# A change to a kernel

A Trainium2 kernel in raw Bass. Each change is traced through the code before it is run; then its result is given, and at the end why.

## The inputs

From the reference program:

~~~python
D_MODEL = 1024
BATCH = 1
SEQ = 512
DEPTH = 1
DEC_BATCH = 1
DEC_SEQ = 32
PAST_LEN = 256
CHUNK = 64
POOL_WIDTH = 512
POOL_GROUPS = 4
POOL_GROUP_DIM = POOL_WIDTH // POOL_GROUPS
POOL_WINDOWS = (2, 4, 8, 16)
POOL_STATE = max(POOL_WINDOWS) - 1
SB_HEADS = 8
SB_HEAD_DIM = 64
SB_WIDTH = SB_HEADS * SB_HEAD_DIM
Q_BLOCK = 128
D_FF = 4 * D_MODEL
PLE_DIM = 256
IN_WIDTH = POOL_WIDTH + 3 * SB_WIDTH + 2 * D_MODEL
EPS = 1e-6
kernel_name = "stickbreak_pool_hybrid_step"
_drawn_inputs = setup_inputs
def setup_inputs(seed: int = 0) -> dict:
    key = jax.random.key(seed)
    ks = jax.random.split(key, 24)
    f32 = jnp.float32
    def nrm(k, shape, scale):
        return jax.random.normal(k, shape, f32) * scale
    return {
        "x_prompt": nrm(ks[0], (BATCH, SEQ, D_MODEL), 1.0),
        "x_sample": nrm(ks[1], (DEC_BATCH, DEC_SEQ, D_MODEL), 1.0),
        "cache_k": nrm(ks[2], (DEPTH, DEC_BATCH, PAST_LEN, SB_HEADS, SB_HEAD_DIM), 1.0),
        "cache_v": nrm(ks[3], (DEPTH, DEC_BATCH, PAST_LEN, SB_HEADS, SB_HEAD_DIM), 1.0),
        "state_pool": nrm(ks[4], (DEPTH, DEC_BATCH, POOL_STATE, POOL_WIDTH), 1.0),
        "p_prompt": nrm(ks[5], (DEPTH, BATCH, SEQ, PLE_DIM), 1.0),
        "p_sample": nrm(ks[6], (DEPTH, DEC_BATCH, DEC_SEQ, PLE_DIM), 1.0),
        "g_mix": 1.0 + nrm(ks[7], (DEPTH, D_MODEL), 0.05),
        "w_in": nrm(ks[8], (DEPTH, D_MODEL, IN_WIDTH), D_MODEL ** -0.5),
        "b_gate": nrm(ks[9], (DEPTH, 2 * D_MODEL), 0.1),
        "w_pool_grp": nrm(ks[10], (DEPTH, POOL_GROUPS, POOL_GROUP_DIM, POOL_GROUP_DIM), POOL_GROUP_DIM ** -0.5),
        "pool_scale": 1.0 + nrm(ks[11], (DEPTH, POOL_WIDTH), 0.1),
        "w_pool_up": nrm(ks[12], (DEPTH, POOL_WIDTH, D_MODEL), POOL_WIDTH ** -0.5),
        "w_sb_up": nrm(ks[13], (DEPTH, SB_WIDTH, D_MODEL), SB_WIDTH ** -0.5),
        "w_out": nrm(ks[14], (DEPTH, D_MODEL, D_MODEL), D_MODEL ** -0.5),
        "g_mlp": 1.0 + nrm(ks[15], (DEPTH, D_MODEL), 0.05),
        "w_up": nrm(ks[16], (DEPTH, D_MODEL, D_FF), D_MODEL ** -0.5),
        "w_down": nrm(ks[17], (DEPTH, D_FF, D_MODEL), D_FF ** -0.5),
        "g_ple": 1.0 + nrm(ks[18], (DEPTH, D_MODEL), 0.05),
        "w_ple_gate": nrm(ks[19], (DEPTH, D_MODEL, D_MODEL), D_MODEL ** -0.5),
        "w_ple_proj": nrm(ks[20], (DEPTH, PLE_DIM, D_MODEL), PLE_DIM ** -0.5),
        "g_final": 1.0 + nrm(ks[21], (D_MODEL,), 0.05),
    }
def setup_inputs(seed=0):
    import zlib
    import numpy as np
    out = dict(_drawn_inputs(seed))
    spreads = {}
    factors = {'b_gate': 2.691, 'g_ple': 23.213}
    for name, (base, spread) in spreads.items():
        noise = np.random.default_rng([zlib.crc32(name.encode()), seed]).standard_normal(out[name].shape)
        drawn = base * np.exp(spread * noise) if base else spread * noise
        out[name] = __import__('jax').numpy.asarray(drawn.astype(out[name].dtype))
    for name, factor in factors.items():
        out[name] = (out[name] * factor).astype(out[name].dtype)
    return out
~~~

## The kernel

This version passes the check below. Parts that the changes do not touch are left out, as marked.

~~~python
from contextlib import ExitStack
import numpy as np
import concourse.bass as bass
from concourse import mybir
ALU = mybir.AluOpType
ACT = mybir.ActivationFunctionType
F32 = mybir.dt.float32
F32R = mybir.dt.float32r
P = 128
D_MODEL = 1024
SEQ = 512
DEC = 32
PAST = 256
TOK = SEQ + DEC
HALF = TOK // 2
HEADS = 8
DH = 64
PAIRS = HEADS * DH // P
# ... lines 19 to 21 left out
D_FF = 4 * D_MODEL
PLE = 256
EPS = 1e-6
KT = D_MODEL // P
QB = SEQ // P
S1_PER = 8
POOL_SQUARES = KT // 2
# ... lines 29 to 31 left out
CHUNKS = D_FF // D_MODEL
# ... lines 33 to 36 left out
W_RING = 4
RAW_RING = 2
AHEAD = W_RING - 1
N_GRP = T_MIX
N_VS = N_GRP + GROUPS + KT // 2
N_POOL = [N_GRP + GROUPS + m + (m >= KT // 2) for m in range(KT)]
N_ATT = N_GRP + GROUPS + KT + 1
# ... lines 44 to 49 stand in the diff
IN_X = (True, False, True, False, True, False, True)
OPENS = (True, True, False, False, False, True, False)
BY_ACT = (True, True, True, False, False, False, False)
UP_GROUPS = 2 * CHUNKS
LOADS = SIDES
ADDED = {"S1": ("A21", "A22"), "S2": ("A11", "S1"), "S3": ("A21", "A11"), "S4": ("A12", "S2")}
QUARTERS = ("A11", "A21", "A22", "A12")
RAW_BUFS = 10
def stage_results():
# ... lines 59 to 72 left out
    seq.append((("stat3",), 0, False))
# ... lines 74 to 95 left out
LOAD = {name: n for n, name in enumerate(STAGED_LOADS)}
# ... lines 97 to 99 left out
    return T_MLP + 16 * CHUNKS + 5 * (g - UP_GROUPS) + QUARTERS.index(what)
def stored_tile(name):
    if name[0] == "down":
        return T_MLP + 16 * name[1] + 8 + name[2]
    if name[0] == "proj":
# ... lines 105 to 110 stand in the diff
ZS = HEADS * DEC
PADW = STATE + SEQ + STATE + DEC
U_PROMPT = STATE
U_STATE = STATE + SEQ
U_SAMPLE = U_STATE + STATE
# ... lines 116 to 126 left out
def results_by(t):
# ... lines 128 to 137 left out
    if t < T_PLE:
        c, j = divmod(t - T_MLP, T_CHUNK)
        return NTH[("up", 2 * c + j // T_UP, j % T_UP) if j < 2 * T_UP else ("down", c, j - 2 * T_UP)] + 1
    g, j = divmod(t - T_PLE, T_UP + 1)
    return NTH[("ple", g, j) if j < T_UP else ("proj", KT // 2 * g + KT // 2 - 1)] + 1
STAGED = stage_results()
NTH = {name: N_OUT + i for i, (name, _, _) in enumerate(STAGED)}
# ... lines 145 to 151 left out
def hybrid_step_kernel(nc, w_tiles, x_t, p_t, ck_t, cv, state_t, w_grp, vecs,
                       y_t, k_t, v_t, pool_t):
    ctx = ExitStack()
    with ctx:
        def sb(name, shape, dt=F32):
            return ctx.enter_context(nc.sbuf_tensor(name, shape, dt))
        def sem(name):
            return ctx.enter_context(nc.semaphore(name))
        xt = sb("xt", [P, KT, TOK])
        rn = sb("rn", [P, TOK])
# ... lines 162 to 167 stand in the diff
        w_lo = sb("w_lo", [P, W_RING, KT, P], F32R)
        b_hi = sb("b_hi", [P, KT * TOK], F32R)
        b_base = nc.sbuf_base - KT * TOK * 4
# ... lines 171 to 177 stand in the diff
        def at(part, name, shape, dt=F32):
            t = nc.alloc_sbuf_tensor_at(name, shape, dt, offset=place[part])
            place[part] += 4 * int(np.prod(shape[1:]))
            return t
        a_hi = at(0, "a_hi", [P, KT * TOK], F32R)
        a_lo = at(0, "a_lo", [P, KT * TOK], F32R)
        gates = at(0, "gates", [P, 2 * KT, TOK])
        upad = at(1, "upad", [P, GROUPS, PADW])
        ysb = at(1, "ysb", [P, PAIRS, TOK])
        ckt = at(1, "ckt", [P, PAIRS, PAST])
        cvn = at(1, "cvn", [P, PAST // P, HEADS * DH])
        mean0 = [at(1, "mean0_hi", [P, TOK], F32R), at(1, "mean0_lo", [P, TOK], F32R)]
# ... lines 190 to 196 stand in the diff
        u_hi = at(0, "u_hi", [P, 7, KT // 2, HALF], F32R)
        u_lo = at(0, "u_lo", [P, 7, KT // 2, HALF], F32R)
        h_of = at(0, "h_of", [P, 2, 2, TOK])
        raw_more = at(1, "raw_more", [P, RAW_BUFS - RAW_RING, D_MODEL])
        assert place[0] == base + MIXER and place[1] <= base + MIXER + ATTEND
        h_two = nc.alloc_sbuf_tensor_at("h_two", [P, 2, 2, TOK], F32, offset=b_base + 4 * TOK * 4)
        psum = ctx.enter_context(nc.psum_tensor("psum", [P, 8, 512], F32))
        g_mix, g_mlp, g_ple, g_fin, bgate, pscale = (
# ... lines 205 to 210 left out
        def result(n):
            s = result_slot(n)
            return psum[:, 2 * s:2 * s + 2, 0:HALF]
        def pair_result(j, i):
            return result(j if isinstance(i, int) and i == 0 else S1_PER + j)
        flat = psum[:, 4:7, :].rearrange("p a c -> p (a c)")
        z_ps = flat[:, 0:Z_COLS]
        o_ps = psum[:, 7, :]
        zs_ps = psum[:, 4, :]
        zs2_ps = psum[0:DEC, 5, 0:ZS]
        os_ps = psum[:, 6, 0:ZS]
        QOF, KOF, VOF, SOF, GOF = 0, TOK, 2 * TOK, 2 * TOK + SEQ, KT * TOK - GROUPS * P
# ... lines 223 to 229 left out
        work_s2 = work[0:DEC, 2 * ZS:3 * ZS]
        vsn = work[0:DEC, 3 * ZS:3 * ZS + HEADS * DH]
        acc = work[:, 0:TOK]
        var = work[:, TOK:2 * TOK]
        parts = h_of[:, :, :, :].rearrange("p f n t -> p (f n t)").rearrange("p (s c) -> p s c", c=HALF)
# ... lines 235 to 240 left out
        def slot(n):
            return psum[:, 2 * slot_of(n):2 * slot_of(n) + 2, 0:HALF]
        def made(g, half, token_half):
            h = h_two if g == UP_GROUPS + 1 else h_of
            return h[:, half, :, token_half * HALF:(token_half + 1) * HALF]
# ... lines 246 to 251 stand in the diff
        vec_in = sem("vec_in")
        grp_in = sem("grp_in")
        past_in = sem("past_in")
        state_in = sem("state_in")
        half_in = [sem("half_in0"), sem("half_in1")]
# ... lines 257 to 271 left out
        full = sem("full")
# ... lines 273 to 277 left out
        sq_done = sem("sq_done")
# ... lines 279 to 281 left out
        log_done = sem("log_done")
        root_done = sem("root_done")
# ... lines 284 to 312 left out
        mix_done = sem("mix_done")
        bhi_done = sem("bhi_done")
        blo_done = sem("blo_done")
        res_done = sem("res_done")
        hhi_done = sem("hhi_done")
        hlo_done = sem("hlo_done")
# ... lines 319 to 325 stand in the diff
            b = raw_at(n)
            return 16 * ((n + RAW_RING) // RAW_BUFS + (T_MLP // RAW_RING - 1 + b if b < RAW_RING else 1))
        def sum_in(what):
            return {"S1": s1_in, "S2": s2_in, "S3": s3_in, "S4": s4_in}[what]
        def source(t):
# ... lines 331 to 349 left out
        def _(sp):
            first = (("w", 0), ("x", 0), ("x", 1), ("w", 1), ("x", 2), ("x", 3), ("x", 4), ("w", 2), ("x", 5),
                     ("x", 6), ("x", 7))
            for what, n in first:
                if what == "x":
                    sp.dma_start(xt[:, n, :], x_t[n, :, :]).then_inc(x_in[n], 16)
                elif n < 2:
                    part = slice(n * D_MODEL // 2, (n + 1) * D_MODEL // 2)
                    sp.dma_start(raw[:, 0, part], w_tiles[0, :, part]).then_inc(half_in[n], 16)
                else:
                    sp.dma_start(raw[:, 1, :], w_tiles[1, :, :]).then_inc(raw_in[1], 16)
            with sp.Fori(1, T_OUT // RAW_RING + 1) as r:
                for s in range(RAW_RING):
                    sp.wait_ge(wlo_done, r * RAW_RING + (s - RAW_RING + 1))
                    sp.dma_start(raw[:, s, :], w_tiles[r * RAW_RING + s, :, :]).then_inc(raw_in[s], 16)
            def wait_free(n):
                if n < RAW_BUFS - RAW_RING:
                    sp.wait_ge(yblo_done, 2)
                elif n < RAW_BUFS:
                    sp.wait_ge(wlo_done, T_MLP - RAW_RING + raw_at(n) + 1)
                else:
                    name = STAGED_LOADS[n - RAW_BUFS]
                    if name[0] == "down":
                        sp.wait_ge(wlo_done, t_down(name[1], name[2]) + 1)
                    elif name[0] == "p":
                        sp.wait_ge(ptlo_done, name[1] + 1)
                    elif name[0] == "proj":
                        sp.wait_ge(wlo_done, t_ple(name[1], T_UP) + 1)
                    else:
                        g, what = name
                        if what in ("S1", "S2"):
                            sp.wait_ge((s2_in if what == "S1" else s4_in)[g % 2], 16 * (g // 2 + 1))
                        sp.wait_ge(wlo_done, t_group(g, SIDES.index(what)) + 1)
            def staged(n):
                name = STAGED_LOADS[n]
                wait_free(n)
                if name[0] == "p":
                    sp.dma_start(raw_buf(n)[:, 0:TOK], p_t[:, name[1], :]).then_inc(raw_in[raw_at(n)], 16)
                else:
                    sp.dma_start(raw_buf(n), w_tiles[stored_tile(name), :, :]).then_inc(raw_in[raw_at(n)], 16)
            for j, t in enumerate(range(T_OUT + RAW_RING, T_MLP)):
                sp.wait_ge(wlo_done, t - RAW_RING + 1)
                sp.dma_start(raw[:, t % RAW_RING, :], w_tiles[t, :, :]).then_inc(raw_in[t % RAW_RING], 16)
                for n in range(2 * j, min(2 * j + 2, RAW_BUFS - RAW_RING)):
# ... lines 394 to 402 stand in the diff
            pool.memset(ident[:, :], 0.0).then_inc(base_made, 1)
            pool.memset(work[:, 0:P], -1.0).then_inc(base_made, 1)
            pool.memset(work[:, P:2 * P], -1.0).then_inc(base_made, 1)
            for n in range(STATE + 1):
                pool.memset(invc[:, n:n + 1], 1.0 / (n + 1)).then_inc(const_made, 1)
# ... lines 408 to 410 left out
            pool.affine_select(out=ident[:, :], in_=ident[:, :], compare_op=ALU.not_equal, fill=1.0,
# ... lines 412 to 414 left out
            pool.tensor_copy(negone[:, :], work[:, P:2 * P]).then_inc(const_made, 1)
            pool_own_count = [0]
            def link(ins):
                pool_own_count[0] += 1
                ins.then_inc(pool_own, 1)
                pool.wait_ge(pool_own, pool_own_count[0])
            pool.wait_ge(const_made, N_CONST)
            for k in range(POOL_SQUARES):
                x, e = xt[:, k, :], ev[:, 1 + k % 2, 0:TOK]
                pool.wait_ge(x_in[k], 16)
                if k == 0:
                    pool.tensor_tensor(acc, x, x, ALU.mult).then_inc(sq_added, 1)
                else:
                    link(pool.tensor_tensor(e, x, x, ALU.mult))
                    pool.wait_ge(sq_added, k)
                    pool.tensor_tensor(acc, acc, e, ALU.add).then_inc(sq_added, 1)
            def window_sums(g):
                pool.wait_ge(taken, 4 + g * S1_PER)
# ... lines 433 to 444 left out
            def window_mean(g, src):
# ... lines 446 to 449 left out
                link(pool.tensor_tensor(early, early, invc[:, 0:w], ALU.mult))
# ... lines 451 to 453 left out
            def mask_diagonals(done):
                for b in range(QB):
# ... lines 456 to 470 left out
            for ready, done in ((sp_done, spm_done), (prob_done, pm_done)):
                pool.wait_ge(ready, HEADS + 1)
                pool.affine_select(out=new, in_=new, compare_op=ALU.is_gt, fill=0.0,
                                   base=0, pattern=[[0, HEADS], [1, DEC]], channel_multiplier=-1).then_inc(done, 1)
            def second_part(g, what):
# ... lines 476 to 481 left out
                pool.wait_ge(raw_in[raw_at(n)], raw_count(n))
                pool.dma_start(raw_buf(n), src, accum_op=ALU.add).then_inc(sum_in(what)[g % 2], 16)
            for c in range(CHUNKS):
                for g, what in ((0, "S1"), (0, "S2"), (1, "S1"), (0, "S4"), (0, "S3"), (1, "S2"), (1, "S3"), (1, "S4")):
                    second_part(2 * c + g, what)
# ... lines 487 to 492 stand in the diff
            def split(t, i=0, per=0, left=None):
                if left is None:
                    left = results_by(t - W_RING)
                s = t % W_RING
                act.wait_ge(raw_in[t % RAW_RING], 16 * (t // RAW_RING + t % RAW_RING) + i * (16 * per // RAW_RING))
                if left is not None:
                    act.wait_ge(full, left + i * per)
                act.activation(w_hi[:, s, :, :].rearrange("p k c -> p (k c)"), raw[:, t % RAW_RING, :],
                               ACT.Copy).then_inc(whi_done, 1)
            def hi(t):
                src, landed = source(t)
                act.wait_ge(*landed)
                act.wait_ge(full, results_by(t - W_RING))
                act.activation(w_hi[:, t % W_RING, :, :].rearrange("p k c -> p (k c)"), src, ACT.Copy)\
# ... lines 507 to 512 left out
            def input_hi(k, g):
                act.activation(cols(a_hi, k), xt[:, k, :], ACT.Copy, scale=g[:, k:k + 1]).then_inc(xhi_done, 1)
            def square(k, n0, m=None):
                if k >= 2:
                    act.wait_ge(sq_added, n0 + k - 1)
                act.activation(ev[:, 1 + k % 2, 0:TOK], xt[:, k if m is None else m, :], ACT.Square)\
                   .then_inc(sq_done, 1)
            def root(nth):
                act.activation(ev[:, 1, 0:TOK], var, ACT.Ln).then_inc(log_done, 1)
                act.wait_ge(log_done, nth)
                act.activation(ev[:, 1, 0:TOK], ev[:, 1, 0:TOK], ACT.Exp, scale=-0.5).then_inc(root_done, 1)
            def tables(name):
                act.preload_act_table_set(name)
            def half(n, done):
                part = slice(n * D_MODEL // 2, (n + 1) * D_MODEL // 2)
                act.wait_ge(half_in[n], 16)
                act.activation(w_hi[:, 0, :, :].rearrange("p k c -> p (k c)")[:, part], raw[:, 0, part],
                               ACT.Copy).then_inc(done, 1)
# ... lines 531 to 540 left out
            act.dma_start(ev[:, 0, 0:GROUPS * P], w_grp).then_inc(grp_in, 16)
# ... lines 542 to 547 left out
            act.activation(b_hi[:, GOF:GOF + GROUPS * P], ev[:, 0, 0:GROUPS * P], ACT.Copy).then_inc(ghi_done, 1)
# ... lines 549 to 551 left out
            def chain(hh, i):
# ... lines 553 to 556 left out
                act.activation(work[:, :], work[:, :], ACT.Exp, scale=-1.0).then_inc(act_own, 1)
                act.wait_ge(act_own, 2 * g + 2)
                act.activation(work[:, :], work[:, :], ACT.Ln, bias=1.0).then_inc(ln_done, 1)
            def stick_hi(hh, i):
                g = 2 * i + hh
                act.wait_ge(spm_done, g * QB + QB)
                act.activation(b_hi[:, SOF:SOF + Z_COLS], work[:, :], ACT.Copy).then_inc(shi_done, 1)
            def prob(hh, i):
                g = 2 * i + hh
                act.wait_ge(c_done, g + 1)
                act.activation(work[:, :], z_ps, ACT.Exp).then_inc(prob_done, 1)
            def prob_hi(hh, i):
                g = 2 * i + hh
                act.wait_ge(pm_done, g * QB + QB)
                act.activation(b_hi[:, SOF:SOF + Z_COLS], work[:, :], ACT.Copy).then_inc(phi_done, 1)
            def mean_hi(g):
# ... lines 573 to 575 left out
                act.activation(out[:, SEQ:TOK], upad[:, g, U_SAMPLE:PADW], ACT.Copy).then_inc(mhi_done, 1)
# ... lines 577 to 579 left out
            def pair(i):
                first = isinstance(i, int) and i == 0
# ... lines 582 to 584 left out
                act.wait_ge(taken, 1 + i * S1_PER)
                act.activation(b_hi[:, QOF:QOF + TOK], ev[:, 0, 0:TOK], ACT.Copy).then_inc(qkhi_done, 1)
                split(AHEAD + 1, i, S1_PER, 1)
                act.wait_ge(taken, 2 + i * S1_PER)
                act.activation(b_hi[:, KOF:KOF + TOK], ev[:, 1, 0:TOK], ACT.Copy).then_inc(qkhi_done, 1)
                act.dma_start(k_t[i, :, :], ev[:, 1, 0:TOK]).then_inc(kv_out[0], 16)
# ... lines 591 to 598 left out
                act.wait_ge(taken, 3 + i * S1_PER)
                act.dma_start(v_t[i, :, :], ev[:, 2, 0:TOK]).then_inc(kv_out[1], 16)
                act.wait_ge(vt_done, i + 1)
                act.activation(b_hi[:, VOF:VOF + SEQ], o_ps, ACT.Copy).then_inc(vhi_done, 1)
# ... lines 603 to 627 left out
            def group_hi(g):
                act.wait_ge(full, N_GRP + g + 1)
                act.activation(halves(cols(a_hi, PAIRS + g)), result(N_GRP + g), ACT.Copy,
                               scale=pscale[:, g:g + 1]).then_inc(ghi_done, 1)
# ... lines 632 to 640 left out
            act.activation(av[:, :, 0:SEQ], ysb[:, :, 0:SEQ], ACT.Copy).then_inc(ybhi_done, 1)
# ... lines 642 to 646 left out
            act.activation(work_s, work_s, ACT.Exp, scale=-1.0).then_inc(act_own, 1)
            act.activation(work_s2, work_s2, ACT.Exp, scale=-1.0).then_inc(act_own, 1)
            act.wait_ge(act_own, 2 * HEADS + 4)
            act.activation(work_s, work_s, ACT.Ln, bias=1.0).then_inc(act_own, 1)
            act.activation(work_s2, work_s2, ACT.Ln, bias=1.0).then_inc(ln_done, 1)
            split(T_MIX + 3 + AHEAD)
            act.wait_ge(c_done, HEADS + 1)
            act.activation(work_s, zs_ps, ACT.Exp).then_inc(act_own, 1)
            act.activation(work_s2, zs2_ps, ACT.Exp).then_inc(prob_done, 1)
            tables(SIGMOID)
            act.wait_ge(y_done, HEADS + 2)
            act.activation(av[:, :, SEQ:TOK], ysb[:, :, SEQ:TOK], ACT.Copy).then_inc(ybhi_done, 1)
            act.wait_ge(taken, T_MIX)
            for m in range(KT):
                sigmoid(KT + m)
            for m in range(KT):
# ... lines 663 to 665 left out
                act.activation(cols(b_hi, m), gates[:, m, :], ACT.Copy).then_inc(bhi_done, 1)
# ... lines 667 to 691 left out
            act.wait_ge(full, N_OUT)
            act.wait_ge(blo_done, KT)
            ahead(T_OUT)
            for q in range(KT):
                act.wait_ge(taken, N_OUT + q + 1)
                operand_hi(0, q, g_mlp, T_OUT + q)
            def copy_quarter(g, n, s):
                act.wait_ge(full, n + 1)
                half, token_half = {"A11": (0, 0), "S1": (1, 1), "S2": (0, 1)}[SIDES[s]]
                act.activation(made(g, half, token_half), slot(n), ACT.Copy).then_inc(copied, 1)
            def half_made(g, half):
                if half == 0:
                    act.wait_ge(rel_done, 2 * g + 2)
                else:
                    n = NTH[("up" if g < UP_GROUPS else "ple", g % UP_GROUPS, SIDES.index("A22"))]
                    act.wait_ge(taken, taken_count(n))
# ... lines 708 to 713 left out
            def up_group(g):
                for s in range(T_UP):
# ... lines 716 to 727 left out
                    if g == 0 and s == 3:
                        act.wait_ge(taken, taken_count(NTH[("stat1",)]))
                        root(2)
            for c in range(CHUNKS):
# ... lines 732 to 738 left out
                else:
                    act.wait_ge(hlo_done, 2 * UP_GROUPS)
                    for q in range(KT):
                        act.wait_ge(taken, taken_count(NTH[("down", c, q)]))
                        operand_hi(1, q, g_ple, t_down(c, q))
            def embedding_hi(k):
                n = LOAD[("p", k)]
                act.wait_ge(raw_in[raw_at(n)], raw_count(n))
                act.activation(b_hi[:, k * TOK:(k + 1) * TOK], raw_buf(n)[:, 0:TOK], ACT.Copy).then_inc(pt_done, 1)
# ... lines 748 to 751 left out
            for g in range(2):
                for s in range(T_UP):
                    n = NTH[("ple", g, s)]
# ... lines 755 to 757 left out
                    if g == 0 and s == 3:
                        act.wait_ge(taken, taken_count(NTH[("stat2",)]))
                        root(3)
# ... lines 761 to 768 left out
                    if BY_ACT[s]:
                        copy_quarter(UP_GROUPS + g, n, s)
                ahead(t_ple(g, T_UP))
                gate_sigmoid(g, 1)
            tables(LOG_EXP)
            for q in range(KT // 2, KT):
# ... lines 775 to 782 stand in the diff
        @block.tensor
        def _(pe):
            def product(out, hi, lo, rhi, rlo, first, last, check=True):
                pe.matmul(out, hi, rhi, start=first, stop=False, skip_group_check=True)
                pe.matmul(out, hi, rlo, start=False, stop=False, skip_group_check=True)
                return pe.matmul(out, lo, rhi, start=False, stop=last, skip_group_check=True)
            def take(n, i=0, per=0):
                before = result_before(n) if isinstance(i, int) and i == 0 else n - 2
                if before is not None:
                    pe.wait_ge(taken, taken_by(before) + i * per)
            def dense(base, s, ks, acts, ready=None, weights_ready=None, opens=True, closes=True):
                for q, (k, wk) in enumerate(ks):
# ... lines 795 to 799 left out
                    for h in range(2):
                        pe.matmul(base[:, h, :], w_hi[:, s, wk, :], cols(hi, k, h * HALF, (h + 1) * HALF),
                                  start=(opens and q == 0), stop=False, skip_group_check=True)
                    for h in range(2):
                        pe.matmul(base[:, h, :], w_hi[:, s, wk, :], cols(lo, k, h * HALF, (h + 1) * HALF),
                                  start=False, stop=False, skip_group_check=True)
                    for h in range(2):
                        mm = pe.matmul(base[:, h, :], w_lo[:, s, wk, :],
                                       cols(hi, k, h * HALF, (h + 1) * HALF),
                                       start=False, stop=(closes and q == len(ks) - 1), skip_group_check=True)
                return mm
# ... lines 811 to 814 left out
            B = (b_hi, b_lo)
            def tile(j, i):
                weights(j, i, S1_PER)
                take(j, i, S1_PER)
                dense(pair_result(j, i), j % W_RING, ALL, A).then_inc(full, 1)
            def stats(n):
                out = psum[:, 6:8, 0:HALF] if n is None else result(n)
                for h in range(2):
                    mm = pe.matmul(out[:, h, :], negone[:, :].bitcast(F32), acc[:, h * HALF:(h + 1) * HALF],
                                   start=True, stop=True)
                return mm
            def scores(hh, i):
# ... lines 827 to 829 left out
                for b in range(QB):
# ... lines 831 to 833 left out
                    mm = product(z, b_hi[r, keys], b_lo[r, keys], b_hi[r, qs], b_lo[r, qs], b != 3, b != 1)
                mm.then_inc(z_done, 1)
            def sums(hh, i):
                g = 2 * i + hh
                pe.wait_ge(slo_done, g + 1)
                for b in range(QB):
                    for c in range(b, QB):
                        lhs = negtri if c == b else negone
                        z = z_ps[:, Z_OFF[b] + P * (c - b):Z_OFF[b] + Z_LEN[b]]
                        for part in (b_hi, b_lo):
                            mm = pe.matmul(z, lhs[:, :], part[:, SOF + Z_OFF[c]:SOF + Z_OFF[c] + Z_LEN[c]],
                                           start=False, stop=(c == QB - 1), skip_group_check=True)
                mm.then_inc(c_done, 1)
            def outputs(hh, i):
# ... lines 848 to 853 left out
                for b in range(QB):
                    vs = slice(VOF + P * b, VOF + P * (b + 1))
                    ps = slice(SOF + Z_OFF[b], SOF + Z_OFF[b] + Z_LEN[b])
                    mm = product(o_ps[:, P * b:SEQ], b_hi[:, vs], b_lo[:, vs], b_hi[:, ps], b_lo[:, ps],
                                 b == 0, b == QB - 1)
                mm.then_inc(o_done, 1)
            def v_rows(i):
                pe.wait_ge(taken, 3 + i * S1_PER)
                if not (isinstance(i, int) and i == 0):
                    pe.wait_ge(y_done, 2 * i)
                for b in range(QB):
                    mm = pe.transpose(o_ps[:, P * b:P * (b + 1)], ev[:, 2, P * b:P * (b + 1)], ident[:, :])
                mm.then_inc(vt_done, 1)
            def group(g):
# ... lines 868 to 874 left out
                for h in range(2):
                    c = slice(h * HALF, (h + 1) * HALF)
                    mm = product(result(n)[:, h, :], b_hi[:, wg], b_lo[:, wg], hi[:, c], lo[:, c], True, True)
                mm.then_inc(full, 1)
            def pool_part(m):
# ... lines 880 to 882 left out
                dense(result(n), t % W_RING, [(PAIRS + k, m % 2 * 4 + k) for k in range(4)], A,
                      (lambda k: (taken, N_GRP + 1 + k - PAIRS)) if m == 0 else None).then_inc(full, 1)
            def pair(i):
                first = isinstance(i, int) and i == 0
                if first:
                    dense(result(0), 0, ALL, A, lambda k: (xlo_done, k + 1),
                          lambda k: (half_lo_done, 1) if k < KT // 2 else (wlo_done, 1)).then_inc(full, 1)
# ... lines 890 to 899 left out
                if first:
                    pe.wait_ge(var_done, 1)
                    tile(3, i)
                    pe.wait_ge(taken, 4)
# ... lines 904 to 934 left out
            for p in range(PAIRS):
                mm = pe.matmul(zs2_ps[:, p * 2 * DEC:(p + 1) * 2 * DEC], kst[:, p, :], qbd[:, p, :],
                               start=(p == 0), stop=False, skip_group_check=True)
            mm.then_inc(z_done, 1)
            take(N_VS)
            for p in range(PAIRS):
                mm = pe.transpose(psum[0:DEC, 2 * result_slot(N_VS), P * p:P * (p + 1)], vst[:, p, :], ident[:, :])
            mm.then_inc(full, 1)
            pool_part(4)
            pool_part(5)
            pe.wait_ge(spm_done, HEADS * QB + 1)
# ... lines 946 to 952 left out
            pe.matmul(zs2_ps, tri[0:DEC, 0:DEC], work_s2, start=False, stop=True,
                      skip_group_check=True).then_inc(c_done, 1)
            pool_part(6)
            pe.wait_ge(pm_done, HEADS * QB + 1)
            pe.wait_ge(taken, N_VS + 1)
            for p in range(PAIRS):
# ... lines 959 to 963 left out
                mm = pe.matmul(o, vsn[:, P * p:P * (p + 1)], work_s2[:, q], start=False, stop=True,
                               skip_group_check=True)
            mm.then_inc(o_done, 1)
            pool_part(7)
            for m in range(KT):
# ... lines 969 to 973 left out
                dense(result(n), t % W_RING, [(k, m % 2 * 4 + k) for k in range(4)], A).then_inc(full, 1)
# ... lines 975 to 983 left out
            for q in range(KT):
# ... lines 985 to 987 left out
                dense(slot(n), t % W_RING, ALL, B,
                      (lambda k: (blo_done, k + 1)) if q == 0 else None).then_inc(full, 1)
            def product_of(t, n, s, made_by=None):
# ... lines 991 to 993 left out
                for k in range(KT // 2):
                    if made_by is not None:
                        pe.wait_ge(ulo_done, made_by + 3 * k + (1 if op in (B11, NT1) else 3 if op in (T3, T4) else 2))
                    for w_part, u_part in ((w_hi, u_hi), (w_hi, u_lo), (w_lo, u_hi)):
                        for two in range(2):
                            mm = pe.matmul(out[:, two, :], w_part[:, t % W_RING, 2 * k + two, :],
# ... lines 1000 to 1003 left out
            def statistics(name, n_squares):
                place_for(NTH[(name,)])
                pe.wait_ge(sq_added, n_squares)
                out = slot(NTH[(name,)])
                for h in range(2):
                    mm = pe.matmul(out[:, h, :], negone[:, :].bitcast(F32), acc[:, h * HALF:(h + 1) * HALF],
                                   start=True, stop=True)
                mm.then_inc(full, 1)
            def group_of(stage, g, tiles, made_by=None, stat=None, n_squares=0):
                for s in range(T_UP):
                    product_of(tiles + s, NTH[(stage, g, s)], s, made_by).then_inc(full, 1)
                    if s == 2 and stat:
                        statistics(stat, n_squares)
            def down(c):
                for ks, nth in (((0, 1), 1), ((4, 5), 2), ((2, 3), 3), ((6, 7), 4)):
                    for q in range(2):
# ... lines 1020 to 1023 left out
                        if q == 0:
                            pe.wait_ge(hlo_done, 4 * c + nth)
                        mm = dense(slot(n), t % W_RING, [(k, k) for k in ks], B, opens=(nth == 1), closes=(nth == 4))
                        if nth == 4:
                            mm.then_inc(full, 1)
                for q in range(2, KT):
                    t, n = t_down(c, q), NTH[("down", c, q)]
                    weights(t)
                    place_for(n)
                    dense(slot(n), t % W_RING, ALL, B).then_inc(full, 1)
            for c in range(CHUNKS):
                first = c == 0
                group_of("up", 2 * c, t_up(2 * c, 0), 0 if first else None, "stat1" if first else None, 2 * KT)
                group_of("up", 2 * c + 1, t_up(2 * c + 1, 0))
                down(c)
            def embedding(q):
                g = q // (KT // 2)
                t, n = t_ple(g, T_UP), NTH[("proj", q)]
# ... lines 1042 to 1046 left out
                for k in range(PLE // P):
                    wk = k * (KT // 2) + q % (KT // 2)
                    for h in range(2):
                        c = slice(k * TOK + h * HALF, k * TOK + (h + 1) * HALF)
                        mm = product(slot(n)[:, h, :], w_hi[:, t % W_RING, wk, :], w_lo[:, t % W_RING, wk, :],
                                     b_hi[:, c], b_lo[:, c], k == 0, k == PLE // P - 1)
                mm.then_inc(full, 1)
            for g in range(2):
                first = g == 0
                group_of("ple", g, t_ple(g, 0), 3 * KT // 2 if first else None, "stat2" if first else None, 3 * KT)
                for q in range(KT // 2):
                    embedding(KT // 2 * g + q)
            n = NTH[("stat3",)]
            place_for(n)
            for q in range(KT // 2 - 1, KT):
                m = PROJ_ORDER[q]
                if q < KT // 2:
                    pe.wait_ge(sq_added, 3 * KT + KT // 2)
# ... lines 1065 to 1074 stand in the diff
            def link(ins):
                own[0] += 1
                ins.then_inc(dve_own, 1)
                dve.wait_ge(dve_own, own[0])
            def split(t, i=0, per=0):
                s = t % W_RING
# ... lines 1081 to 1091 left out
            def input_lo(k, g, n0):
                dve.wait_ge(xhi_done, n0 + k + 1)
                dve.scalar_tensor_tensor(out=cols(a_lo, k), in0=xt[:, k, :], scalar=g[:, k:k + 1],
                                         in1=cols(a_hi, k), op0=ALU.mult, op1=ALU.subtract).then_inc(xlo_done, 1)
            def add_square(k, n0):
                dve.wait_ge(sq_done, n0 - POOL_SQUARES + k + 1)
                e = ev[:, 1 + k % 2, 0:TOK]
                if k == 0:
                    dve.tensor_copy(acc, e).then_inc(sq_added, 1)
                else:
                    dve.wait_ge(sq_added, n0 + k)
                    dve.tensor_tensor(acc, acc, e, ALU.add).then_inc(sq_added, 1)
            def inverse_rms(sums, nth, signal):
                variance(sums, signal)
                root_step(nth)
            def variance(sums, signal):
                dve.tensor_scalar(halves(var), sums, -1.0 / D_MODEL, EPS, ALU.mult, ALU.add).then_inc(signal, 1)
            def root_step(nth):
                dve.wait_ge(root_done, nth)
                r, t = ev[:, 1, 0:TOK], ev[:, 2, 0:TOK]
                link(dve.scalar_tensor_tensor(out=t, in0=r, scalar=-0.5, in1=r, op0=ALU.mult, op1=ALU.mult))
                link(dve.tensor_tensor(t, t, var, ALU.mult))
                link(dve.scalar_tensor_tensor(out=rn[:, :], in0=t, scalar=1.5, in1=r, op0=ALU.add, op1=ALU.mult))
            def normed(n, out, i=0, per=0, banks=None):
                dve.wait_ge(full, n + 1 + i * per)
# ... lines 1117 to 1141 left out
            def stick(hh, i):
                g = 2 * i + hh
                dve.wait_ge(ln_done, g + 1)
                dve.scalar_tensor_tensor(out=work[:, :], in0=z_ps, scalar=0.0, in1=work[:, :],
                                         op0=ALU.max, op1=ALU.add).then_inc(sp_done, 1)
# ... lines 1147 to 1158 left out
            def gate(jj, i):
                j = 4 + jj
                dve.wait_ge(full, j + 1 + i * S1_PER)
                dve.tensor_tensor(halves(gates[:, 4 * i + jj, :]), pair_result(j, i), halves(rn[:, :]), ALU.mult)\
                   .then_inc(taken, 1)
# ... lines 1164 to 1169 left out
            def group_lo(g):
                dve.wait_ge(ghi_done, g + 2)
                dve.scalar_tensor_tensor(out=halves(cols(a_lo, PAIRS + g)), in0=result(N_GRP + g),
                                         scalar=pscale[:, g:g + 1], in1=halves(cols(a_hi, PAIRS + g)),
                                         op0=ALU.mult, op1=ALU.subtract).then_inc(taken, 1)
            def pair(i):
                first = isinstance(i, int) and i == 0
# ... lines 1177 to 1180 left out
                dve.wait_ge(full, 1 + i * S1_PER)
                dve.scalar_tensor_tensor(out=halves(q), in0=pair_result(0, i), scalar=DH ** -0.5, in1=halves(rn[:, :]),
                                         op0=ALU.mult, op1=ALU.mult).then_inc(taken, 1)
                dve.wait_ge(taken, 1 + i * S1_PER)
# ... lines 1185 to 1193 left out
                normed(1, k, i, S1_PER, pair_result(1, i)).then_inc(taken, 1)
                dve.wait_ge(taken, 2 + i * S1_PER)
# ... lines 1196 to 1204 left out
                normed(2, v, i, S1_PER, pair_result(2, i)).then_inc(taken, 1)
                dve.wait_ge(taken, 3 + i * S1_PER)
# ... lines 1207 to 1211 left out
                dve.wait_ge(full, 4 + i * S1_PER)
# ... lines 1213 to 1216 left out
                dve.tensor_tensor(u[:, U_SAMPLE:PADW], pair_result(3, i)[:, 1, SEQ - HALF:HALF],
                                  rn[:, SEQ:TOK], ALU.mult).then_inc(taken, 1)
# ... lines 1219 to 1254 left out
            def heads_lo(nth, c):
                dve.wait_ge(ybhi_done, nth)
                dve.tensor_tensor(al[:, :, c], ysb[:, :, c], ah[:, :, c], ALU.subtract).then_inc(yblo_done, 1)
            def gated(n, g, nth):
                dve.wait_ge(sig_done, nth)
                dve.wait_ge(full, n + 1)
                dve.tensor_tensor(halves(gates[:, g, :]), result(n), halves(gates[:, g, :]), ALU.mult)\
                   .then_inc(taken, 1)
# ... lines 1263 to 1274 left out
            dve.wait_ge(full, N_VS + 1)
            dve.tensor_copy(vsn, psum[0:DEC, 2 * result_slot(N_VS), :]).then_inc(taken, 1)
            dve.wait_ge(ln_done, HEADS + 1)
            dve.scalar_tensor_tensor(out=work_s, in0=zs_ps, scalar=0.0, in1=work_s, op0=ALU.max, op1=ALU.add)
            dve.scalar_tensor_tensor(out=work_s2, in0=zs2_ps, scalar=0.0, in1=work_s2,
                                     op0=ALU.max, op1=ALU.add).then_inc(sp_done, 1)
# ... lines 1281 to 1284 left out
            for h in range(2):
                r = slice(DH * h, DH * (h + 1))
                o = os_ps.rearrange("p (k q) -> p k q", k=PAIRS)
                dve.tensor_copy(ysb[r, :, SEQ:TOK], o[r, :, DEC * h:DEC * (h + 1)]).then_inc(y_done, 1)
# ... lines 1289 to 1291 left out
            for m in range(KT):
# ... lines 1293 to 1295 left out
                dve.wait_ge(taken, N_ATT + m + 1)
# ... lines 1297 to 1301 left out
            def add_residual(n, m):
                dve.wait_ge(full, n + 1)
                dve.tensor_tensor(halves(xt[:, m, :]), slot(n), halves(xt[:, m, :]), ALU.add).then_inc(taken, 1)
            def operand_lo(nth, q, t):
                m, j = ORDER[q], ORDER[q] % 4
                of = 3 * (KT // 2 * nth + j)
                def low(first, last, at, made):
                    dve.wait_ge(uhi_done, made)
                    dve.tensor_tensor(u_lo[:, first:last + 1, j, :], parts[:, at:at + last - first + 1, :],
                                      u_hi[:, first:last + 1, j, :], ALU.subtract).then_inc(ulo_done, 1)
                if q < KT - 1:
                    ahead(t + 1)
                dve.wait_ge(xg_done, KT * nth + q + 1)
# ... lines 1315 to 1340 left out
            def add_quarter(g, n, s):
# ... lines 1342 to 1344 left out
                dve.wait_ge(copied, copied_count(NTH[(stage, g % UP_GROUPS, 2)]))
                dve.wait_ge(full, n + 1)
                dve.tensor_tensor(c, c, slot(n), ALU.add).then_inc(taken, 1)
            rn_of = [rn[:, i * HALF:(i + 1) * HALF].unsqueeze(1).broadcast_to([P, 2, HALF]) for i in range(2)]
            def scaled_first(g):
                stage = "up" if g < UP_GROUPS else "ple"
                dve.wait_ge(taken, taken_count(NTH[(stage, g % UP_GROUPS, SIDES.index("A12"))]))
                h = h_two if g == UP_GROUPS + 1 else h_of
                if g < UP_GROUPS:
                    dve.scalar_tensor_tensor(out=h[:, 0, :, :], in0=h[:, 0, :, :], scalar=0.0, in1=rn_twice,
                                             op0=ALU.max, op1=ALU.mult).then_inc(rel_done, 1)
                else:
                    dve.tensor_tensor(h[:, 0, :, :], h[:, 0, :, :], rn_twice, ALU.mult).then_inc(rel_done, 1)
            def scaled_second(g, side):
# ... lines 1359 to 1361 left out
                if side == "S3":
                    c, i = made(g, 1, 1), 1
                    dve.wait_ge(taken, taken_count(n))
                    dve.scalar_tensor_tensor(out=c, in0=c, scalar=relu[0], in1=rn_of[i],
                                             op0=relu[1], op1=ALU.mult).then_inc(rel_done, 1)
                else:
                    c, i = made(g, 1, 0), 0
                    dve.wait_ge(full, n + 1)
                    dve.scalar_tensor_tensor(out=c, in0=slot(n), scalar=relu[0], in1=rn_of[i],
                                             op0=relu[1], op1=ALU.mult).then_inc(taken, 1)
# ... lines 1372 to 1376 left out
            def statistics(name):
                dve.wait_ge(full, NTH[(name,)] + 1)
                variance(slot(NTH[(name,)]), taken)
# ... lines 1380 to 1398 left out
            for c in range(CHUNKS):
# ... lines 1400 to 1404 left out
                for q in range(KT):
                    if c < CHUNKS - 1:
                        if q:
                            ahead(t_down(c, q))
                        add_residual(NTH[("down", c, q)], ORDER[q])
                    else:
                        add_residual(NTH[("down", c, q)], ORDER[q])
# ... lines 1412 to 1416 left out
            def embedded(q):
                m, g, n = PROJ_ORDER[q], q // (KT // 2), NTH[("proj", q)]
                h = (h_two if g else h_of)[:, m // 4, m % 2, :]
                dve.wait_ge(psig_done, 2 * g + m // 4 + 1)
                dve.wait_ge(full, n + 1)
                dve.tensor_tensor(halves(h), slot(n), halves(h), ALU.mult).then_inc(taken, 1)
                dve.wait_ge(taken, taken_count(n))
                dve.tensor_tensor(xt[:, m, :], xt[:, m, :], h, ALU.add).then_inc(res_done, 1)
            for g in range(2):
                for s in range(T_UP):
                    ahead(t_ple(g, s))
                    if s == 3 and g == 0:
                        statistics("stat2")
# ... lines 1430 to 1433 left out
                    if SIDES[s] in ("S4", "S3", "A12"):
                        add_quarter(UP_GROUPS + g, NTH[("ple", g, s)], s)
                    if s == 3 and g == 0:
                        root_step(3)
                    if SIDES[s] == "S3":
                        scaled_second(UP_GROUPS + g, "S3")
                    if SIDES[s] == "A12":
                        scaled_first(UP_GROUPS + g)
                scaled_second(UP_GROUPS + g, "A22")
# ... lines 1443 to 1453 stand in the diff
           g_mix, w_in, b_gate, w_pool_grp, pool_scale, w_pool_up, w_sb_up, w_out,
           g_mlp, w_up, w_down, g_ple, w_ple_gate, w_ple_proj, g_final):
    import concourse.bacc as bacc
    from concourse.bass_utils import run_bass_kernel_spmd
    def rows(a):
# ... lines 1459 to 1481 left out
    def group_tiles(w, starts):
        quarters = {"A11": (0, 0), "A21": (1, 0), "A22": (1, 1), "A12": (0, 1)}
        out = []
        for what in QUARTERS:
            half, k_half = quarters[what]
            c = np.concatenate([w[:, a:a + P] for a in starts[half]], axis=1)[k_half * D_MODEL // 2:][:D_MODEL // 2]
# ... lines 1488 to 1512 left out
    ins = [nc.dram_tensor(n, a.shape, F32, kind="ExternalInput").ap() for n, a in arrays.items()]
# ... lines 1514 to 1523 left out
~~~

## The check

Each version is built for the chip and then run in the instruction-level simulator with its race detector on. The run must end, and the outputs must be finite and agree with the reference within bounds. A version can fail by a data race, a semaphore race, a deadlock, NaN or inf, wrong values, a read of memory that it has not written, or a refusal by the build. The simulator fills memory that was never written with NaN and refuses most reads of bytes that still belong to an earlier tile.

## Change 1, to the kernel above

~~~diff
--- before.py
+++ after.py
@@ -44,6 +44,7 @@
 N_OUT = N_ATT + KT
 ORDER = (0, 4, 1, 5, 2, 6, 3, 7)
 PROJ_ORDER = (0, 1, 4, 5, 2, 3, 6, 7)
+POOL_LAST = (0, 1)
 SIDES = ("A11", "S1", "S2", "S4", "S3", "A12", "A22")
 NT1, B11, B21, B22, NT2, T3, T4 = range(7)
 OPERAND = (B11, NT1, NT2, B22, T3, B21, T4)
@@ -105,6 +106,7 @@
         return T_MLP + 16 * CHUNKS + 5 * name[1] + 4
     g, what = name
     return quarter_tile(g, ADDED[what][0] if what in ADDED else what)
+BLOCKS = (0, P, 2 * P, 3 * P, TOK - P)
 Z_OFF = (0, 512, 1024, 896)
 Z_LEN = tuple(SEQ - P * b for b in range(QB))
 Z_COLS = sum(Z_LEN)
@@ -162,6 +164,7 @@
         ev = sb("ev", [P, 3, 576])
         work = sb("work", [P, Z_COLS])
         negone = sb("negone", [P, P], F32R)
+        ident = sb("ident", [P, P])
         vec = sb("vec", [P, 4 * KT + 2 * KT + GROUPS])
         invc = sb("invc", [P, STATE + 1])
         w_hi = sb("w_hi", [P, W_RING, KT, P], F32R)
@@ -171,7 +174,7 @@
         b_lo = sb("b_lo", [P, KT * TOK], F32R)
         raw = sb("raw", [P, RAW_RING, D_MODEL])
         MIXER, ATTEND = 4 * KT * TOK * 4, 4 * (GROUPS * PADW + PAIRS * TOK + 2 * PAIRS * PAST + 2 * TOK
-                                               + 2 * PAIRS * DEC + 2 * PAIRS * DEC + 2 * P)
+                                               + 2 * PAIRS * DEC + 2 * PAIRS * DEC + P)
         rest = ctx.enter_context(nc.sbuf_tensor("rest", [P, (MIXER + ATTEND) // 4], F32))
         base = nc.sbuf_base - (MIXER + ATTEND)
         place = [base, base + MIXER]
@@ -190,7 +193,6 @@
         qbd = at(1, "qbd", [P, PAIRS, 2 * DEC])
         kst = at(1, "kst", [P, PAIRS, DEC])
         vst = at(1, "vst", [P, PAIRS, DEC])
-        ident = at(1, "ident", [P, P])
         negtri = at(1, "negtri", [P, P], F32R)
         assert place == [base + MIXER, base + MIXER + ATTEND]
         place = [base, base + MIXER]
@@ -246,6 +248,8 @@
         def made_half(g, half):
             h = h_two if g == UP_GROUPS + 1 else h_of
             return h[:, half, :, :].rearrange("p n t -> p (n t)")
+        var_of_token, root_of_token, rn_of_token = (ev[:, 0, 8 * i:8 * i + len(BLOCKS)] for i in range(3))
+        rn_ps = psum[:, 2:4, :].rearrange("p a c -> p (a c)")[:, 0:TOK]
         rn_twice = rn[:, :].unsqueeze(1).broadcast_to([P, 2, TOK])
         taken = sem("taken")
         x_in = [sem(f"x_in{k}") for k in range(KT)]
@@ -319,7 +323,12 @@
         pt_done = sem("pt_done")
         ptlo_done = sem("ptlo_done")
         psig_done = sem("psig_done")
+        rn_done = sem("rn_done")
+        rn_spread = sem("rn_spread")
+        rn_copied = sem("rn_copied")
+        xg_last = sem("xg_last")
         fin_done = sem("fin_done")
+        fin_pool = sem("fin_pool")
         out_done = sem("out_done")
         pool_out = sem("pool_out")
         def raw_count(n):
@@ -394,9 +403,16 @@
                     staged(n)
             for n in range(RAW_BUFS - RAW_RING, len(STAGED_LOADS)):
                 staged(n)
+            by_dve = [m for m in range(KT) if m not in POOL_LAST]
             for k in range(KT):
-                sp.wait_ge(fin_done, k + 1)
-                sp.dma_start(y_t[k, :, :], xt[:, k, :]).then_inc(out_done, 16)
+                if k % 4 == 2:
+                    m = POOL_LAST[k // 4]
+                    sp.wait_ge(fin_pool, k // 4 + 1)
+                else:
+                    nth = k - (k + 1) // 4
+                    m = by_dve[nth]
+                    sp.wait_ge(fin_done, nth + 1)
+                sp.dma_start(y_t[m, :, :], xt[:, m, :]).then_inc(out_done, 16)
             sp.wait_ge(out_done, 16 * KT)
         @block.gpsimd
         def _(pool):
@@ -487,6 +503,10 @@
             for g in range(2):
                 for what in ("S1", "S2", "S3", "S4"):
                     second_part(UP_GROUPS + g, what)
+            pool.wait_ge(rn_copied, 1)
+            pool.wait_ge(xg_last, len(POOL_LAST))
+            for m in POOL_LAST:
+                pool.tensor_tensor(xt[:, m, :], xt[:, m, :], rn[:, :], ALU.mult).then_inc(fin_pool, 1)
         @block.scalar
         def _(act):
             act.dma_start(vec[:, :], vecs).then_inc(vec_in, 16)
@@ -775,8 +795,15 @@
                 m = PROJ_ORDER[q]
                 act.wait_ge(res_done, q + 1)
                 act.activation(h_two[:, m // 4, m % 2, :], xt[:, m, :], ACT.Square).then_inc(sq_done, 1)
+            for m in POOL_LAST:
+                act.wait_ge(sq_done, 4 * KT - POOL_SQUARES)
+                act.activation(xt[:, m, :], xt[:, m, :], ACT.Copy, scale=g_fin[:, m:m + 1]).then_inc(xg_last, 1)
             act.wait_ge(taken, taken_count(NTH[("stat3",)]))
-            root(4)
+            act.activation(root_of_token, var_of_token, ACT.Ln).then_inc(log_done, 1)
+            act.wait_ge(log_done, 4)
+            act.activation(root_of_token, root_of_token, ACT.Exp, scale=-0.5).then_inc(root_done, 1)
+            act.wait_ge(rn_spread, 1)
+            act.activation(rn[:, :], rn_ps, ACT.Copy).then_inc(rn_copied, 1)
             act.wait_ge(pool_out, 32)
             for s in kv_out:
                 act.wait_ge(s, 16 * PAIRS)
@@ -1065,10 +1092,16 @@
                 else:
                     pe.wait_ge(sq_done, 4 * KT - POOL_SQUARES - (KT - 1 - q))
                 squares = acc if q < KT // 2 else h_two[:, m // 4, m % 2, :]
-                for h in range(2):
-                    mm = pe.matmul(slot(n)[:, h, :], negone[:, :].bitcast(F32), squares[:, h * HALF:(h + 1) * HALF],
-                                   start=(q == KT // 2 - 1), stop=(q == KT - 1), skip_group_check=True)
+                for b, first in enumerate(BLOCKS):
+                    mm = pe.matmul(slot(n)[:, 0, b:b + 1], squares[:, first:first + P], negone[:, 0:1].bitcast(F32),
+                                   start=(q == KT // 2 - 1 and b == 0), stop=(q == KT - 1), skip_group_check=True)
             mm.then_inc(full, 1)
+            pe.wait_ge(rn_done, 1)
+            for b, first in enumerate(BLOCKS):
+                skip = b * P - first if b * P > first else 0
+                mm = pe.matmul(rn_ps[:, first + skip:first + P], rn_of_token[:, b:b + 1].broadcast_to([P, P]),
+                               ident[:, skip:P], start=(b in (0, QB)), stop=True, skip_group_check=True)
+            mm.then_inc(rn_spread, 1)
         @block.vector
         def _(dve):
             own = [0]
@@ -1443,11 +1476,20 @@
                 ahead(t_ple(g, T_UP))
                 for q in range(KT // 2):
                     embedded(KT // 2 * g + q)
-            statistics("stat3")
-            root_step(4)
+            n = NTH[("stat3",)]
+            dve.wait_ge(full, n + 1)
+            dve.tensor_scalar(var_of_token, slot(n)[:, 0, 0:len(BLOCKS)], -1.0 / D_MODEL, EPS, ALU.mult, ALU.add)\
+               .then_inc(taken, 1)
+            dve.wait_ge(root_done, 4)
+            t, r = rn_of_token, root_of_token
+            link(dve.scalar_tensor_tensor(out=t, in0=r, scalar=-0.5, in1=r, op0=ALU.mult, op1=ALU.mult))
+            link(dve.tensor_tensor(t, t, var_of_token, ALU.mult))
+            dve.scalar_tensor_tensor(out=t, in0=t, scalar=1.5, in1=r, op0=ALU.add, op1=ALU.mult).then_inc(rn_done, 1)
+            dve.wait_ge(rn_spread, 1)
             for m in range(KT):
-                dve.scalar_tensor_tensor(out=xt[:, m, :], in0=xt[:, m, :], scalar=g_fin[:, m:m + 1],
-                                         in1=rn[:, :], op0=ALU.mult, op1=ALU.mult).then_inc(fin_done, 1)
+                if m not in POOL_LAST:
+                    dve.scalar_tensor_tensor(out=xt[:, m, :], in0=xt[:, m, :], scalar=g_fin[:, m:m + 1],
+                                             in1=rn_ps, op0=ALU.mult, op1=ALU.mult).then_inc(fin_done, 1)
 _SHAPES = [("y_t", (KT, P, TOK)), ("k_t", (PAIRS, P, TOK)), ("v_t", (PAIRS, P, TOK)),
            ("pool_t", (2, P, GROUPS, STATE))]
 def kernel(x_prompt, x_sample, cache_k, cache_v, state_pool, p_prompt, p_sample,
~~~

### Trace

1. The diff, hunk by hunk.
- `POOL_LAST = (0, 1)` and `BLOCKS = (0, 128, 256, 384, 416)` are new constants.
- `ident` moves from the overlay region `at(1, ...)` to its own `sb`; `ATTEND` loses one `P`.
- `var_of_token`, `root_of_token`, `rn_of_token` are `ev[:, 0, 0:5]`, `8:13`, `16:21`; `rn_ps` is 544 columns of PSUM banks 2 and 3.
- New semaphores: `rn_done`, `rn_spread`, `rn_copied`, `xg_last`, `fin_pool`.
- SP stores `y_t` in a new order.
- GpSimd multiplies `xt[:, 0]` and `xt[:, 1]` by `rn`.
- ScalarE prescales those two tiles, computes the root on 5 columns and copies `rn_ps` to `rn`.
- TensorE makes token-major statistics, then spreads the result over partitions.
- VectorE works on 5 columns and finishes the other six tiles from PSUM.

2. Space and layout. `ident` adds 512 bytes per partition and `rest` gives up 512, so the total is level. Does `assert place == [...]` hold? One `P` leaves both the sum and the allocations, so yes. Does `raw_more` still fit? ATTEND in floats is 4*574 + 4*544 + 2*4*256 + 2*544 + 256 + 256 + 128 = 2296 + 2176 + 2048 + 1088 + 640 = 8248. `raw_more` needs 8*1024 = 8192. It fits by 56 floats. `place[0]` needs 2*7*4*272 + 4*544 = 17408 = 4*8*544, unchanged.

3. Why does `ident` move? `raw_more` overlays region 1, so the old identity would be overwritten by the late phase. With its own tensor, the bytes from `pool.memset(ident...)` and `affine_select` survive. PE already reads it in `v_rows`, so its construction precedes this new read.

4. Statistics. For q = 3 the operand is `acc`; for q = 4..7 it is `h_two` with m = 2, 3, 6, 7. The stationary `squares[:, first:first+P]` is [128, 128], the moving `negone[:, 0:1]` is [128, 1], and the output is [128, 1] in column b. The last block is columns 416:544, inside 544.
Does the single `start` lose anything? At q = 3, b = 0 it clears the written-bits of the whole bank. Columns 1..4 then find clear bits and overwrite, and q = 4..7 accumulate. The Trainium skill's page on PSUM gives just this idiom for disjoint columns. All five columns read by VectorE are written.

5. Scale and sign. Column b holds minus the sum of squares for token first + p. `tensor_scalar` by `-1.0 / D_MODEL` plus `EPS` gives the variance. ScalarE takes Ln and Exp(-0.5); VectorE does t = -0.5*r*r, t *= var, t = (t + 1.5)*r, the same Newton step as `root_step`.

6. Handshake counts. The old `statistics` raised `taken` once; the new instruction does too. `log_done` and `root_done` reach 4 as `root(4)` did. VectorE reads `var_of_token` after `root_done`, which follows ScalarE's wait on `taken`. Both intermediate writes of `rn_of_token` pass through `link`; the last raises `rn_done`, for which PE waits. No read is unsignalled.

7. Spread. `lhsT[k, m] = rn[k]` for every m through `broadcast_to([P, P])`, and the moving operand is the identity, so out[m, n] = rn[n]. For b = 0..3, `skip` is 0. For b = 4, `b * P` = 512 exceeds 416, so `skip` = 96; the output is columns 512:544 and `ident[:, 96:128]` selects tokens 512..543.
The first four outputs fill bank 2 and the fifth is in bank 3, so none crosses a bank. `start` is true for b = 0 and b = 4, one per bank. Blocks 1..3 overwrite clear columns. Both operands are fp32; the stationary has step 0. The Trainium skill does not forbid such a step.

8. Are banks 2 and 3 free when PE writes them? VectorE raises `rn_done` after `embedded` has waited on `taken` for every projection, and after its read of `stat3`. Even if `slot(stat3)` is this pair, its reader is finished. Earlier ScalarE quarter copies fed VectorE work through `copied`. The overwrite is ordered.

9. Is `rn` safe to overwrite from ScalarE? Its last VectorE readers are `scaled_first` and `scaled_second` of group 9, which are before the embeddings. Their results are signalled and consumed before `rn_done`; then PE raises `rn_spread`, for which ScalarE waits. GpSimd waits on `rn_copied`. GpSimd touches only SBUF here, so its lack of PSUM access is respected.

10. Prescaled tiles. ScalarE waits for `sq_done` at 28 = 4*8 - 4, the full total that PE also uses at q = 7, so every square has read its tile. `res_done` at 8 covers the VectorE additions. `xt[:, 0]` and `xt[:, 1]` are scaled in place and raise `xg_last` to 2, for which GpSimd waits. VectorE excludes both tiles. No tile is scaled twice.
For the other six tiles, PE's wait for 28 precedes `full`, which precedes VectorE, so ScalarE's reads of `xt` are over.

11. Stores. k = 0, 1, 3, 4, 5, 7 give nth = 0, 1, 2, 3, 4, 5 and m = 2..7, waiting for `fin_done` 1..6. k = 2 and 6 give m = 0 and 1 with `fin_pool` 1 and 2. Eight stores make `out_done` 128. There is no cycle: GpSimd needs only ScalarE signals, and ScalarE never waits on GpSimd's finish.

12. Concurrent PSUM reads. ScalarE runs `act.activation(rn[:, :], rn_ps, ...)` after `rn_spread`, while VectorE runs with `in1=rn_ps` after the same signal. Does anything order the two? Nothing printed does; they read the same banks and partitions together.
Neither writes those bytes, so as bytes they are not a conflicting pair. The Trainium skill's page on PSUM, however, says that simultaneous reads from two engines in one bank and quadrant raise a collision on the chip. That is a real hardware hazard. Whether the check's race detector counts read against read as a bank conflict is not settled by the printed lines. This remains the one open risk.

13. Operand legality. VectorE's final instruction has one PSUM tensor, one SBUF tensor and an SBUF scalar, within the one-PSUM-input limit. `rn_ps` spans two banks as a read; `z_ps` already spans three. The per-partition scale on a Copy is the form used by `input_hi`.

14. Weighing. Values, counts, space and dependencies all close. The only candidate fault is the bank sharing of step 12. It would be met on nearly every schedule if reads are checked against reads, and the outcome would then be a bank conflict. With no write in the pair, the simulator's values stay right, so a pass is the likelier forecast, with substantial doubt. The riskiest new access is that shared read of `rn_ps`; its data ordering is closed by `mm.then_inc(rn_spread, 1)`.

Verdict before the run: it passes the check (chance of passing: 64 in 100).

### Result

The version failed with a data race.

~~~text
PsumBankConflict: PSUM bank conflict (core 0): Activation READ(psum) and the earlier DVE READ(psum) both use PSUM bank 2, partitions 0-31, and nothing orders them: the earlier instruction is DVE instruction #549 and engine Activation is only synchronized with DVE instructions through #543.
Prior Instruction I-9001 : DVE TensorScalarPtr out=[dt.float32@xt_set+3808:[[4352, 128], [1, 544]]] in=[dt.float32@xt_set+3808:[[4352, 128], [1, 544]], dt.float32@vec_set+31:[[52, 128], [1, 1]], dt.float32@psum_set+1024:[[4096, 128], [1, 544]]] op0=AluOpType.mult reverse0=False op1=AluOpType.mult reverse1=False apply_transpose=False is_tensor_scalar_addr=False is_scalar_tensor_tensor=True is_tensor_tensor_scan=False negate_second_output=False  update:S[fin_done]++1
Current Instruction I-1662 : ACT Activation wait:S[rn_spread]>=1 out=[dt.float32@rn_set:[[544, 128], [1, 544]]] in=[dt.float32@psum_set+1024:[[4096, 128], [1, 544]], 0, 1, 0] func=ActivationFunctionType.Copy  update:S[rn_copied]++1
~~~

## Trying a fix

Step 12 found this. I-1662 is ScalarE's `act.activation(rn[:, :], rn_ps, ...)`; I-9001 (DVE #549) is VectorE's final `scalar_tensor_tensor`. Both wait only for `rn_spread` and read bank 2, partitions 0-31; ScalarE knows DVE only through #543. VectorE must also wait for `rn_copied`.

~~~diff
--- before.py
+++ after.py
@@ -1487,4 +1487,5 @@
             dve.scalar_tensor_tensor(out=t, in0=t, scalar=1.5, in1=r, op0=ALU.add, op1=ALU.mult).then_inc(rn_done, 1)
             dve.wait_ge(rn_spread, 1)
+            dve.wait_ge(rn_copied, 1)
             for m in range(KT):
                 if m not in POOL_LAST:
~~~

ScalarE's single copy reads both banks and raises `rn_copied` to 1, so all six VectorE reads of `rn_ps` follow it. The copy depends only on earlier VectorE work, through `rn_done` and `rn_spread`, so no cycle arises. Counts and space stay level, and GpSimd still finishes its two tiles from `rn`. The remaining risk is a fault further on, in the GpSimd products or the reordered stores, whose waits appear complete. Chance of passing: 91 in 100.

The patched version passed the check.

The run confirms that ordering VectorE's six reads of `rn_ps` after ScalarE's copy removes the bank conflict, and that nothing behind it fails the check; the patched version was not run on a chip. The patch cures the fault. It gives up any overlap of the copy with VectorE's six multiplies. ScalarE could instead wait for `fin_done` at 6, which would hold back GpSimd's two tiles.

## Why change 1 failed

The deciding rule is that two engines may not read one PSUM bank in the same quadrant at once. The PSUM page of the Trainium skill states it for silicon: reads collide too, and the colliding readers mostly get wrong data. On silicon the fault appears when the two reads overlap in time. Before the change, VectorE alone read the `stat3` result from PSUM, and the final multiplies took `rn` from SBUF.

The trace in hindsight. Step 12 found the exact pair and the page's rule, and left open whether the check counts read against read. The false step is step 14's "so a pass is the likelier forecast": it let the absence of a write decide, although the PSUM page includes ScalarE-read with VectorE-read among the collisions. It weighed simulated values, although the check judges ordering as well.

Step 9 stands: group 9 is `UP_GROUPS + 1`, which holds the last VectorE readers of `rn`, and the ordering it claims through `rn_done` does hold.

Step 7's bank arithmetic (512 columns in bank 2, 32 in bank 3) stands. Step 8 stands too: the spread itself needed no further order, and the patched version leaves it as it was.

To carry over. When a change lets ScalarE and VectorE both read one PSUM bank, whether the same result or not, check that their reads are ordered or lie in different banks or quadrants; read against read collides too.
